# One transformer layer with compressed, windowed and forgetting attention plus MLP

A Trainium2 kernel in Tile, and a series of changes to it. Each change is traced through the code, then its result is given.

Weights arrive in pieces of 1024 columns by `nc.sync` DMAs; `Ring.split` turns each half of a piece, or in `ring2` a whole piece, into a rounded high part on ScalarE and a remainder on VectorE or GpSimd, and `mm3` sums three products of such parts on TensorE. A first loop, with the fetch before it, loads `xT`, builds the query projections and computes the row scale `r1`; the code after it builds the other projections and the compressed keys and values. A software-pipelined loop then runs the attention jobs through score, softmax, transpose and value product, with projection matmuls as filler between them. The output projection, the MLP and the final normalisation follow. Each tag has a fixed number of slots, and the eight PSUM banks are shared out as three `S`, two `T`, two `O` and one `acc`.

## The inputs

The reference program's inputs, by name, type and shape:

~~~text
x: float32 [1, 512, 1024]
g_attn: float32 [1, 1024]
w_in: float32 [1, 1024, 2848]
b_f: float32 [1, 8]
b_gate: float32 [1, 24]
cmpk_pe: float32 [1, 32, 64]
cmpk_w1: float32 [1, 2048, 256]
cmpk_b1: float32 [1, 256]
cmpk_w2: float32 [1, 256, 64]
cmpk_b2: float32 [1, 64]
cmpv_pe: float32 [1, 32, 64]
cmpv_w1: float32 [1, 2048, 256]
cmpv_b1: float32 [1, 256]
cmpv_w2: float32 [1, 256, 64]
cmpv_b2: float32 [1, 64]
g_fox: float32 [1, 512]
g_nsa: float32 [1, 512]
w_out: float32 [1, 1024, 1024]
g_mlp: float32 [1, 1024]
w_up: float32 [1, 1024, 4096]
w_down: float32 [1, 4096, 1024]
g_final: float32 [1024]
~~~

## The kernel

This version passes the check below. Parts that the changes do not touch are left out, as marked.

~~~python
import math
from collections import deque
from contextlib import ExitStack
import numpy as np
import concourse.bass as bass
import concourse.tile as tile
from concourse import mybir
F32 = mybir.dt.float32
F32R = mybir.dt.float32r
AF = mybir.ActivationFunctionType
ALU = mybir.AluOpType
P = 128
D = 1024
S = 512
NT = 4
NK = 8
DH = 64
NSTK = 20
NWARM = 10
AHEAD = 14
CMP = {1: ((0, 0),), 2: ((0, 1),), 8: ((1, 0),), 9: ((1, 1),)}
FILL = [3, 3, 2, 4, 4, 4, 4, 3, 3, 2] + [4] * 15
ON_POOL = {11, 14, 17, 19, 20} | set(range(22, 32))
BIG = 1e30
EPS = 1e-6
GELU_C = math.sqrt(2.0 / math.pi)
C_GA, C_GM, C_GF, C_GN, C_BFG, C_PEK, C_PEV, C_SEL = 0, 8, 16, 20, 24, 25, 41, 57
C_ID = 72
C_MASK = C_ID + 128
C_MC = C_MASK + 512
C_CQ = C_MC + 128
C_CK = C_CQ + 512
C_CC = C_CK + 512
C_B1 = C_CC + 128
C_B2 = C_B1 + 512
C_W2 = C_B2 + 128
C_END = C_W2 + 256
def hybrid_layer(tc, x, xT, wp, wfg, cst, gfin, out):
    nc = tc.nc
    uid = [0]
    def nm(s):
        uid[0] += 1
        return f"{s}_{uid[0]}"
    def f32(ap):
        return ap.bitcast(F32)
    stacks = {}
    def open_pool(name, side, **kw):
        stacks[name] = ExitStack()
        return stacks[name].enter_context(tc.tile_pool(name=name, bufs=1, side=side, reuse_waits="tile", **kw))
    def close_pool(*names):
        for n in names:
            stacks.pop(n).close()
# ... lines 53 to 65 left out
    psp = psum.enter_context(tc.tile_pool(name="psp", bufs=1, space=bass.MemoryType.PSUM))
    n_banks = {"S": 3, "T": 2, "O": 2, "acc": 1}
    def stk(n, dt=F32R):
        return pp.tile([P, S], dt, tag="stk", name=nm(n), bufs=NSTK)
    def big(n, dt=F32R):
        return xp.tile([P, 8, S], dt, tag="big", name=nm(n), bufs=2)
    def t6(n, shape, dt=F32):
        return atp.tile(shape, dt, tag="t6", name=nm(n), bufs=4)
    def t8(n, dt=F32R):
        return atp.tile([P, 4, S], dt, tag="t8", name=nm(n), bufs=2)
    def w2k(n, dt=F32):
        return atp.tile([P, S], dt, tag="w2", name=nm(n), bufs=4)
    def sp3(n, dt=F32):
        return atp.tile([P, S], dt, tag="sp3", name=nm(n), bufs=2)
    def bank(tag):
        return psp.tile([P, 512], F32, tag=tag, name=nm(tag), bufs=n_banks[tag])
    def sub(eng, o, a, b):
        eng.tensor_tensor(o, a, b, op=ALU.subtract)
    next_piece = [0]
    class Ring:
        def __init__(self, pool, nh, nr, parts):
            self.pool, self.nh, self.nr, self.parts = pool, nh, nr, parts
            self.raws, self.queue, self.defer, self.auto, self.more = deque(), deque(), None, 0, None
        def fetch(self, between=None):
            i = next_piece[0]
            next_piece[0] += 1
            if self.more and i % 2:
                raw = self.more()
            else:
                raw = self.pool.tile([P, 1024], F32, tag="wr", name=nm("wr"), bufs=self.nr)
            self.raws.append((i, raw))
            for k in range(2 if between else 1):
                c = slice(512 * k, 512 * k + 512) if between else slice(0, 1024)
                nc.sync.dma_start(raw[:, c], wp[i, :, c])
                if between:
                    between(k)
        def split(self):
            if not self.raws:
                self.fetch()
            i, raw = self.raws[0]
            if not self.queue or len(self.queue[-1][0]) == self.parts:
                self.queue.append(([], []))
            w = self.queue[-1]
            n = 1024 // self.parts
            c = slice(n * len(w[0]), n * len(w[0]) + n)
            hi = self.pool.tile([P, n], F32R, tag="wh", name=nm("wh"), bufs=self.nh * self.parts)
            lo = self.pool.tile([P, n], F32R, tag="wl", name=nm("wl"), bufs=self.nh * self.parts)
            w[0].append(hi)
            w[1].append(lo)
            last = len(w[0]) == self.parts
            def low():
                sub(nc.gpsimd if i in ON_POOL else nc.vector, lo, raw[:, c], f32(hi))
                while last and len(self.raws) < self.auto:
                    self.fetch()
            high = lambda: nc.scalar.activation(hi, raw[:, c], AF.Copy)
            if self.defer is None:
                high()
                low()
            else:
                self.defer.append((high, low))
            if last:
                self.raws.popleft()
        def ahead(self, n=1):
            for _ in range(n * self.parts):
                self.split()
        def piece(self):
            if not self.queue:
                self.ahead()
            return self.queue.popleft()
    ring = Ring(rp, 3, 2, 2)
    def part(w, a, n):
        k, c = divmod(a, 1024 // len(w[0]))
        return w[0][k][:, c:c + n], w[1][k][:, c:c + n]
    def mm3(ps, lh, ll, rh, rl, first, last):
        nc.tensor.matmul(ps, lh, rh, start=first, stop=False)
        nc.tensor.matmul(ps, ll, rh, start=False, stop=False)
        nc.tensor.matmul(ps, lh, rl, start=False, stop=last)
    def rsqrt(ss, scale, n, rname):
        v = cp.tile([P, n], F32, tag=f"rv{n}", name=nm("rv"), bufs=2)
        r = cp.tile([P, n], F32, tag=rname, name=nm(rname))
        t = cp.tile([P, n], F32, tag=f"rt{n}", name=nm("rt"), bufs=2)
        nc.vector.tensor_scalar(v, ss, scale, EPS, op0=ALU.mult, op1=ALU.add)
        nc.scalar.activation(t, v, AF.Ln)
        nc.scalar.activation(r, t, AF.Exp, scale=-0.5)
        nc.vector.tensor_mul(t, r, r)
        nc.vector.tensor_mul(t, t, v)
        nc.vector.tensor_scalar(t, t, -0.5, 1.5, op0=ALU.mult, op1=ALU.add)
        nc.vector.tensor_mul(r, r, t)
        return r
    warm = w2k("warm")[:, 0:P]
    nc.gpsimd.memset(warm, 0.0)
    ps = bank("acc")
    for _ in range(NWARM):
        nc.tensor.matmul(ps[:, 0:P], warm, warm, start=True, stop=True)
    c1 = cp.tile([P, C_ID], F32, name="c1")
    nc.scalar.dma_start(c1, cst[:, 0:C_ID])
    ga, gm = c1[:, C_GA:C_GA + 8], c1[:, C_GM:C_GM + 8]
    gf, gn = c1[:, C_GF:C_GF + 4], c1[:, C_GN:C_GN + 4]
    bfg = c1[0:32, C_BFG:C_BFG + 1]
    pek, pev = c1[:, C_PEK:C_PEK + 16], c1[:, C_PEV:C_PEV + 16]
    xh, xl = big("xh"), big("xl")
    raws = {}
    def load_x(k0, n):
        if k0 % 2 == 0:
            raws[k0 // 2] = t6("xr", [P, 2, S])
        raw = raws[k0 // 2][:, k0 % 2:k0 % 2 + n, :]
        nc.sync.dma_start(raw, xT[:, k0:k0 + n, :])
        for k in range(n):
            kt = k0 + k
            nc.scalar.activation(xh[:, kt, :], raw[:, k, :], AF.Copy, scale=ga[:, kt:kt + 1])
            nc.vector.scalar_tensor_tensor(xl[:, kt, :], raw[:, k, :], ga[:, kt:kt + 1], f32(xh[:, kt, :]),
                                           op0=ALU.mult, op1=ALU.subtract)
    def square_x(i):
        r = raws[i]
        nc.scalar.activation(r, r, AF.Square)
        for k in range(2):
            if i or k:
                nc.gpsimd.tensor_tensor(raws[0][:, 0, :], raws[0][:, 0, :], r[:, k, :], op=ALU.add)
    def natural_piece(banks, w, m, ks=(0, 1)):
        for k in ks:
            kt = 2 * m + k
            for tb in range(NT):
                tok = slice(tb * P, tb * P + P)
                mm3(banks[tb], xh[:, kt, tok], xl[:, kt, tok], *part(w, k * 512, 512), kt == 0, kt == 7)
    def trans_unit(ps, w, kts=range(NK)):
        for kt in kts:
            mm3(ps, *part(w, kt * P, P), xh[:, kt, :], xl[:, kt, :], kt == 0, kt == 7)
    def rope(outt, ps, tab, tb, nh, dup=False):
        w = nh * 64
        v = ps[:, 0:w].rearrange("p (h d) -> p h d", d=64)
        t1 = w2k("rt1")[:, 0:w].rearrange("p (h d) -> p h d", d=64)
        t2 = sp3("rt2")[:, 0:w].rearrange("p (h d) -> p h d", d=64)
        nc.vector.tensor_tensor(t1, v, tab[:, tb, 0, :].unsqueeze(1).to_broadcast([P, nh, 64]), op=ALU.mult)
# ... lines 199 to 203 left out
        if dup:
            t1, t2 = [t.unsqueeze(2).to_broadcast([P, nh, 2, 64]) for t in (t1, t2)]
        nc.gpsimd.tensor_tensor(outt, t1, t2, op=ALU.add)
    def q_stack(A, B, src, eng=None):
        nc.scalar.activation(A[0:64, :], src[0:64, :], AF.Copy)
        nc.scalar.activation(B[64:128, :], src[64:128, :], AF.Copy)
        sub(eng or nc.vector, A[64:128, :], src[0:64, :], f32(A[0:64, :]))
        sub(eng or nc.vector, B[0:64, :], src[64:128, :], f32(B[64:128, :]))
    def norm_row():
        ps = bank("T")
        for tb in range(NT):
            nc.tensor.transpose(ps[:, tb * P:tb * P + P], r1[:, tb:tb + 1].to_broadcast([P, P]), ident)
        nc.scalar.activation(rb, ps, AF.Copy)
    def cc(a, n):
        return c3[a][:, 0:n]
    def q_trans(pr):
        ps = bank("T")
        for tb in range(NT):
            nc.tensor.transpose(ps[:, tb * P:tb * P + P], qn[:, tb, 2 * pr:2 * pr + 2, :].rearrange("p h d -> p (h d)"), ident)
        q_stack(QS[2 * pr], QS[2 * pr + 1], ps)
    def cmp_in(which):
        pe = (pek, pev)[which]
        xf = t6("xf", [P, 16, 2, 32])
        t = XX[which]
        nc.gpsimd.memset(xf[:, :, :, 31:32], 0.0)
        for g in range(2):
            src = bass.AP(tensor=t.tensor, offset=t[:, g, 0:1].offset, ap=[list(t.ap[0]), [1, 16], [8, 31]])
            nc.vector.tensor_tensor(xf[:, :, g, 0:31], src, pe.unsqueeze(2).to_broadcast([P, 16, 31]), op=ALU.add)
        yield
        xv = xf.rearrange("p l g n -> p l (g n)")
        ch = t8("ch").rearrange("p k s -> p (k s)").rearrange("p (l c) -> p l c", l=16)
        CH.append(ch)
        nc.scalar.activation(ch[:, :, 0:64], xv, AF.Copy)
        sub(nc.vector, ch[:, :, 64:128], xv, f32(ch[:, :, 0:64]))
        yield
    cbank, cmps = {}, {}
    def cmp_first(p):
        which = p // 4
        if p % 4 == 0:
            cbank[which] = bank(("acc", "T")[which])
        ps = cbank[which][:, 0:256]
        w = ring.piece()
        for k in range(4):
            kt = 4 * (p % 4) + k
            wh, wl = part(w, 256 * k, 256)
            nc.tensor.matmul(ps, CH[which][:, kt, :], wh, start=kt == 0, stop=False)
            nc.tensor.matmul(ps, CH[which][:, kt, :], wl, start=False, stop=kt == 15)
    def cmp_bias(which):
        ps = cbank[which][:, 0:256]
        hs = hb[64 * which:64 * which + 64, :]
        t = w2k("hl")[0:64, 0:256]
        nc.scalar.activation(t, ps[64:128, :], AF.Copy)
        nc.vector.tensor_tensor(t, ps[0:64, :], t, op=ALU.add)
        nc.vector.tensor_tensor(hs, t, cc(C_B1 + 256 * which, 256)[0:64, :], op=ALU.add)
    def cmp_hidden():
        pt = bank("S")
        for k in range(2):
            nc.tensor.transpose(pt[:, P * k:P * k + P], hb[:, P * k:P * k + P], ident)
        ptv = pt[:, 0:256].rearrange("p (k w j) -> p k w j", k=2, w=2)
        nc.scalar.activation(hh, ptv[:, :, 0, :], AF.Copy)
        nc.vector.tensor_sub(hl, ptv[:, :, 0, :], f32(hh))
        for k in range(2):
            v = ptv[:, k, 1, :].rearrange("p (g n) -> p g n", g=2).unsqueeze(2).to_broadcast([P, 2, 4, 32])
            nc.scalar.activation(vhh[:, k], v, AF.Copy)
            nc.vector.tensor_sub(vhl[:, k], v, f32(vhh[:, k]))
    def cmp_second():
        pk = bank("S")
        for k in range(2):
            mm3(pk[0:64, 0:64], hh[:, k, :], hl[:, k, :], w2h[:, k, :], w2l[:, k, :], k == 0, k == 1)
        for g in range(2):
            for k in range(2):
                mm3(pk[:, 64 + 64 * g:128 + 64 * g], vhh[:, k, g].rearrange("p h n -> p (h n)"),
                    vhl[:, k, g].rearrange("p h n -> p (h n)"), w2h[:, 2 + k, :], w2l[:, 2 + k, :], k == 0, k == 1)
        kt_ = w2k("kcn")
        kc, kr, k2 = [kt_[0:64, 64 * i:64 * i + 64] for i in range(3)]
        kd = kt_[0:64, 256:384].rearrange("p (a d) -> p a d", a=2)
        vf = kt_[:, 384:512].rearrange("p (g d) -> p g d", g=2)
        nc.vector.tensor_tensor(kc, pk[0:64, 0:64], cc(C_B2, 64)[0:64, :], op=ALU.add)
        nc.vector.tensor_tensor(vf, pk[:, 64:192].rearrange("p (g d) -> p g d", g=2),
                                cc(C_B2, 128)[:, 64:128].unsqueeze(1).to_broadcast([P, 2, 64]), op=ALU.add)
        tab = cc(C_CC, 128)[0:64, :]
        nc.vector.tensor_mul(kr, kc, tab[:, 0:64])
        nc.vector.tensor_mul(k2[:, 0:32], kc[:, 32:64], tab[:, 64:96])
        nc.vector.tensor_mul(k2[:, 32:64], kc[:, 0:32], tab[:, 96:128])
        nc.vector.tensor_tensor(kd, kr.unsqueeze(1).to_broadcast([64, 2, 64]), k2.unsqueeze(1).to_broadcast([64, 2, 64]), op=ALU.add)
        nc.scalar.activation(VC[:, :, 0:64], vf, AF.Copy)
        nc.vector.tensor_sub(VC[:, :, 64:128], vf, f32(VC[:, :, 0:64]))
        cmps["kd"] = kd
    def cmp_keys():
        pt2 = bank("S")
        nc.tensor.transpose(pt2[:, 0:64], cmps["kd"].rearrange("p a d -> p (a d)"), ident[0:64, 0:64])
        pv = pt2[:, 0:64].rearrange("p (g n) -> p g n", g=2)
        nc.scalar.activation(KC[:, :, 0:32], pv, AF.Copy)
        nc.vector.tensor_sub(KC[:, :, 32:64], pv, f32(KC[:, :, 0:32]))
    def k_trans(i):
        ps = bank("S")
        for tb in range(NT):
            nc.tensor.transpose(ps[:, tb * P:tb * P + P], kn[:, tb, i].rearrange("p a d -> p (a d)"), ident)
        nc.scalar.activation(KH[i], ps, AF.Copy)
        nc.vector.tensor_sub(KL[i], ps, f32(KH[i]))
    def fg_load():
        raw = w2k("fgr").rearrange("p (k c) -> p k c", k=NK)[:, :, 0:32]
        nc.sync.dma_start(raw, wfg)
        return raw
    def fg_weights(raw):
        fgw = w2k("fgw", F32R).rearrange("p (k c) -> p k c", k=NK)
        nc.scalar.activation(fgw[:, :, 0:32], raw, AF.Copy)
        nc.vector.tensor_sub(fgw[:, :, 32:64], raw, f32(fgw[:, :, 0:32]))
        return fgw
    zl = {}
    def fg_logits(fgw):
        ps = bank("acc")
        for kt in range(NK):
            nc.tensor.matmul(ps[0:64, :], fgw[:, kt, :], xh[:, kt, :], start=kt == 0, stop=False)
            nc.tensor.matmul(ps[0:64, :], fgw[:, kt, :], xl[:, kt, :], start=False, stop=kt == 7)
        zl[0], zl[1] = w2k("zl")[0:32, :], w2k("zfg")[0:32, :]
        nc.scalar.activation(zl[0], ps[32:64, :], AF.Copy)
        nc.vector.tensor_tensor(zl[0], ps[0:32, :], zl[0], op=ALU.add)
        nc.vector.tensor_tensor(zl[1], zl[0], rb[0:32, :], op=ALU.mult)
        nc.vector.tensor_scalar(zl[1], zl[1], bfg, None, op0=ALU.add)
        nc.scalar.activation(zl[0], zl[1], AF.Exp, scale=-1.0)
    def gate_trans():
        pg = bank("T")
        for tb in range(NT):
            nc.tensor.transpose(pg[:, tb * 32:tb * 32 + 32], zl[0][:, tb * P:tb * P + P], ident[0:32, 0:32])
        pgv = pg[:, 0:128].rearrange("p (t j) -> p t j", t=NT)
        nc.vector.tensor_scalar(gt, pgv[:, :, 8:32], 1e38, 1.0, op0=ALU.min, op1=ALU.add)
        nc.vector.reciprocal(gt, gt)
    def forget_sums():
        az, cf = w2k("az")[0:8, :], w2k("cf")[0:64, :]
        nc.gpsimd.memset(cf, 0.0)
        zf = zl[1][0:8, :]
        nc.vector.scalar_tensor_tensor(az, zf, -1.0, zf, op0=ALU.mult, op1=ALU.max)
# ... lines 337 to 341 left out
        nc.vector.tensor_tensor_scan(out=cf[0:8, :], data0=ones.to_broadcast([8, S]), data1=az, initial=0.0,
                                     op0=ALU.mult, op1=ALU.add)
        yield
        nc.scalar.activation(cs, cf, AF.Copy)
        yield
        nc.vector.tensor_sub(cs[32:40, :], cf[0:8, :], f32(cs[0:8, :]))
    def kv_out(tb):
        rope(kn[:, tb], kv_banks[tb], ck, tb, 4, dup=True)
        v = kv_banks[tb][:, 256:512].rearrange("p (h d) -> p h d", d=64)
        nc.scalar.activation(VN[:, tb, :, 0:64], v, AF.Copy, scale=r1[:, tb:tb + 1])
        nc.vector.scalar_tensor_tensor(VN[:, tb, :, 64:128], v, r1[:, tb:tb + 1], f32(VN[:, tb, :, 0:64]),
                                       op0=ALU.mult, op1=ALU.subtract)
    def vf_out(tb):
        v = vf_banks[tb].rearrange("p (h d) -> p h d", d=64)
        nc.scalar.activation(VF[:, tb, :, 0:64], v, AF.Copy, scale=r1[:, tb:tb + 1])
        nc.vector.scalar_tensor_tensor(VF[:, tb, :, 64:128], v, r1[:, tb:tb + 1], f32(VF[:, tb, :, 0:64]),
                                       op0=ALU.mult, op1=ALU.subtract)
    def unit_in(i, ps):
        t = stk("xx", F32).rearrange("p (g t) -> p g t", g=2)
        pv = ps.rearrange("p (t l) -> p l t", l=2)
        rv = rb.rearrange("p (t l) -> p l t", l=2)
        for g in range(2):
            for lp in range(2):
                src = slice(g * 64, g * 64 + 64)
                nc.vector.tensor_tensor(t[lp * 64:lp * 64 + 64, g, 0:256], pv[src, lp, :], rv[src, lp, :], op=ALU.mult)
        XX.append(t)
    def gelu():
        nc.vector.tensor_mul(hu, hb, hb)
        nc.vector.scalar_tensor_tensor(hu, hu, 1.0 / 0.044715, hb, op0=ALU.add, op1=ALU.mult)
        nc.scalar.activation(hu, hu, AF.Exp, scale=-2.0 * GELU_C * 0.044715)
        nc.vector.tensor_scalar(hu, hu, 1e38, 1.0, op0=ALU.min, op1=ALU.add)
        nc.vector.reciprocal(hu, hu)
        nc.vector.tensor_mul(hb, hb, hu)
    onesc = cp.tile([P, 2], F32, name="onesc")
    nc.gpsimd.memset(onesc, 1.0)
    ones = cp.tile([8, 1], F32, name="ones")
    nc.gpsimd.memset(ones, 1.0)
    gt = cp.tile([P, NT, 24], F32, name="gt")
    cs = cp.tile([64, S], F32R, name="cs")
    KC = pp.tile([P, 2, 64], F32R, name="KC")
    VC = pp.tile([P, 2, P], F32R, name="VC")
    hh = pp.tile([P, 2, 64], F32R, name="hh")
    hl = pp.tile([P, 2, 64], F32R, name="hl")
    VN = pp.tile([P, NT, 4, P], F32R, name="VN")
    VF = fvp.tile([P, NT, 8, P], F32R, name="VF")
    c2 = cp.tile([P, C_CQ - C_ID], F32, name="c2")
    cq, ck = [stk(n, F32).rearrange("p (t a d) -> p t a d", t=NT, a=2) for n in ("cq", "ck")]
    q_banks = [bank(t) for t in ("S", "S", "O", "O")]
    ring.fetch(between=lambda k: (ring.split(), load_x(k, 1)))
    for m in range(4):
        if m == 0:
            load_x(2, 2)
            ring.fetch()
        else:
            ring.ahead()
        if m < 2:
            load_x(2 * m + 4, 2)
        for i in ((), (0,), (1, 2, 3), ())[m]:
            square_x(i)
        if m == 0:
            nc.sync.dma_start(c2, cst[:, C_ID:C_CQ])
            for i, t in enumerate((cq, ck)):
                nc.sync.dma_start(t.rearrange("p t a d -> p (t a d)"), cst[:, C_CQ + 512 * i:C_CQ + 512 * i + 512])
            fgr = fg_load()
        if m < 3:
            ring.fetch()
        natural_piece(q_banks, ring.piece(), m)
        if m == 2:
            ps = bank("acc")
            for tb in range(NT):
                nc.tensor.matmul(ps[:, 2 * tb:2 * tb + 2], raws[0][:, 0, tb * P:tb * P + P], onesc, start=True, stop=True)
            r1 = rsqrt(ps[:, 0:8].rearrange("p (t a) -> p t a", a=2)[:, :, 0], 1.0 / D, NT, "r1")
    ident, maskn = c2[:, 0:128], c2[:, 128:640]
    mc = c2[:, 640:768].rearrange("p (t n) -> p t n", t=NT)
    ring.auto = 4
    ring.more = lambda: t6("wx", [P, 1024])
    ring.fetch()
    ring.ahead()
    rb = xp.tile([P, S], F32, name="rb")
    for t, eng in ((cq, nc.vector), (ck, nc.gpsimd)):
        v = t.rearrange("p t a d -> p t (a d)")
        eng.tensor_tensor(v, v, r1.unsqueeze(2).to_broadcast([P, NT, P]), op=ALU.mult)
    c3 = {}
    for c, n, i in ((C_CC, 128, 0), (C_B2, 128, 0), (C_W2, 256, 1), (C_B1, 256, 1), (C_B1 + 256, 256, 2)):
        c3[c] = atp.tile([P, P * (i + 1)], F32, tag=f"sp{i}", name=nm("c3"), bufs=2)
        nc.sync.dma_start(c3[c][:, 0:n], cst[:, c:c + n])
    ring.ahead()
    fgw = fg_weights(fgr)
    qn = t8("qn", F32).rearrange("p t (h d) -> p t h d", d=64)
    QS = [stk("qs") for h in range(8)]
    hbu = stk("hbu", F32)
    hb, hu = hbu[:, 0:256], hbu[:, 256:512]
    w2hl = stk("w2hl").rearrange("p (a k d) -> p a k d", a=2, k=4)
    w2h, w2l = w2hl[:, 0], w2hl[:, 1]
    w2v = cc(C_W2, 256).rearrange("p (k d) -> p k d", k=4)
    XX, CH = [], []
    for tb in range(NT):
        rope(qn[:, tb], q_banks[tb], cq, tb, 8)
    ps = bank("acc")
    trans_unit(ps, ring.piece())
    norm_row()
    ring.ahead()
    unit_in(0, ps)
    for _ in cmp_in(0):
        pass
    ring.ahead()
    ps = bank("T")
    trans_unit(ps, ring.piece())
    unit_in(1, ps)
    ring.ahead()
    q_trans(0)
    fg_logits(fgw)
    q_trans(1)
    F2 = [[pp.tile([P, S], F32R, name=f"f2{n}{p}") for n in "qk"] for p in range(2)]
    t = w2k("f2c")
    nc.gpsimd.memset(t, 0.0)
    for p in range(2):
        o = slice(64 - 64 * p, 128 - 64 * p)
        nc.gpsimd.tensor_copy(F2[p][1][o, :], t[o, :])
    for p in range(2):
        o = 64 - 64 * p
        nc.gpsimd.memset(t[o:o + 2, :], 1.0)
        nc.gpsimd.tensor_copy(F2[p][0][o:o + 64, :], t[o:o + 64, :])
    kv_banks = [bank(t) for t in ("S", "S", "O", "O")]
    sums = forget_sums()
    for m in range(4):
        w = ring.piece()
        natural_piece(kv_banks, w, m, (0,))
        ring.split()
        if m < 2:
            q_trans(2 + m)
        if m == 1:
            next(cin)
        natural_piece(kv_banks, w, m, (1,))
        ring.split()
        cmp_first(2 * m)
        if m < 3:
            ring.ahead()
        cmp_first(2 * m + 1)
        if m % 2 == 1:
            cmp_bias(m // 2)
        if m < 3:
            ring.ahead()
        if m == 0:
            cin = cmp_in(1)
            next(cin)
        if m == 1:
            gate_trans()
            nc.scalar.activation(w2h, w2v, AF.Copy)
            sub(nc.vector, w2l, w2v, f32(w2h))
        next(sums, None)
    kn = t8("kn", F32).rearrange("p t (h a d) -> p t h a d", a=2, d=64)
    vf_banks = [bank(t) for t in ("acc", "S", "T", "T")]
    vhh, vhl = [stk(n).rearrange("p (k g h n) -> p k g h n", k=2, g=2, h=4) for n in ("vhh", "vhl")]
    KH = [stk("kh") for i in range(4)]
    KL = [stk("kl") for i in range(4)]
    ring.ahead()
    kv_out(0)
    kv_out(1)
    natural_piece(vf_banks, ring.piece(), 0)
    ring.ahead()
    kv_out(2)
    kv_out(3)
    ring.ahead()
    gelu()
    ring.more, ring.auto = None, 2
    natural_piece(vf_banks, ring.piece(), 1)
    next(sums, None)
    ring.ahead()
    w = ring.piece()
    natural_piece(vf_banks, w, 2, (0,))
    k_trans(0)
    natural_piece(vf_banks, w, 2, (1,))
    cmp_hidden()
    w = ring.piece()
    natural_piece(vf_banks, w, 3, (0,))
    k_trans(2)
    cmp_second()
    natural_piece(vf_banks, w, 3, (1,))
    cmp_keys()
    for tb in range(NT):
        vf_out(tb)
    def cmp_scores(g, qq):
        if qq == 0:
            cmp_p[g] = []
            cmps["cs"] = stk("cs", F32)
        pc, both = cmp_p[g], cmps["cs"]
        if True:
            ps = bank("S")
            for a in range(2):
                qb = 2 * qq + a
                for h in range(4):
                    c = (a * 4 + h) * 64
                    nc.tensor.matmul(ps[:, c:c + 64], QS[4 * g + h][:, qb * P:qb * P + P], KC[:, g, :],
                                     start=True, stop=True)
            pv = ps.rearrange("p (a h j n) -> p a h j n", a=2, h=4, j=2)
            s = both[:, 256 * qq:256 * qq + 256].rearrange("p (a h n) -> p a h n", a=2, h=4)
            for a in range(2):
                nc.vector.tensor_tensor(s[:, a], pv[:, a, :, 0, :], mc[:, 2 * qq + a, :].unsqueeze(1).to_broadcast([P, 4, 32]), op=ALU.add)
                nc.vector.tensor_tensor(s[:, a], pv[:, a, :, 1, :], s[:, a], op=ALU.add)
            m = cp.tile([P, 8], F32, tag="cm", name=nm("cm"), bufs=2)
            sv = s.rearrange("p a h n -> p (a h) n")
            nc.vector.tensor_reduce(m, sv, axis=mybir.AxisListType.X, op=ALU.min)
            nc.vector.tensor_scalar(m, m, 1e20, None, op0=ALU.min)
            nc.vector.tensor_tensor(sv, sv, m.unsqueeze(2).to_broadcast([P, 8, 32]), op=ALU.subtract)
            nc.scalar.activation(s, s, AF.Exp, scale=-1.0)
            pc.append((s, sv, m))
    def cmp_norm(g, qq):
        s, sv, m = cmp_p[g][qq]
        if True:
            nc.vector.tensor_reduce(m, sv, axis=mybir.AxisListType.X, op=ALU.add)
            nc.vector.tensor_scalar(m, m, 0.5, None, op0=ALU.max)
            nc.vector.reciprocal(m, m)
            gv = gt[:, 2 * qq:2 * qq + 2, 12 * g:12 * g + 12].rearrange("p a (h c) -> p a h c", c=3)[:, :, :, 0]
            mv = m.rearrange("p (a h) -> p a h", a=2)
            nc.vector.tensor_tensor(mv, mv, gv, op=ALU.mult)
            nc.vector.tensor_tensor(sv, sv, m.unsqueeze(2).to_broadcast([P, 8, 32]), op=ALU.mult)
    def cmp_trans(pc):
        pt = bank("T")
        for qb in range(NT):
            nc.tensor.transpose(pt[:, qb * P:qb * P + P], pc[qb // 2][0][:, qb % 2].rearrange("p h n -> p (h n)"), ident)
        ch = stk("pch")
        cl = stk("pcl")
        nc.scalar.activation(ch, pt, AF.Copy)
        nc.vector.tensor_sub(cl, pt, f32(ch))
        return ch, cl
    cmp_p, cmp_t, o_bank = {}, {}, {}
    class Job:
        def __init__(self, q, kh, kl, v, bias, gate):
            self.q, self.q2, self.kh, self.kl, self.v, self.bias, self.gate = q, q, kh, kl, v, bias, gate
        def score(self, i):
            w = P * (i + 1)
            if i == 0:
                self.ps, self.p, self.st = [], [], []
            if i != 1:
                self.sb = bank("S")
            ps = self.sb[:, P:P + w] if i == 1 else self.sb[:, 0:w]
            qs = slice(i * P, i * P + P)
            nc.tensor.matmul(ps, self.q[:, qs], self.kh[:, 0:w], start=True, stop=False)
            nc.tensor.matmul(ps, self.q2[:, qs], self.kl[:, 0:w], start=False, stop=True)
            self.ps.append(ps)
        def soft(self, i):
            self.p.append(atp.tile([P, P * (i + 1)], F32, tag=f"sp{i}", name=nm("sp"), bufs=2))
            self.st.append(atp.tile([P, 3], F32, tag="st", name=nm("st"), bufs=16))
            m, den = self.st[i][:, 0:1], self.st[i][:, 1:2]
            nc.vector.tensor_tensor_reduce(out=self.p[i], in0=self.ps[i], in1=self.bias(i), scale=1.0, scalar=1e35,
                                           op0=ALU.add, op1=ALU.min, accum_out=m)
            nc.scalar.activation(self.p[i], self.p[i], AF.Exp, bias=m, scale=-1.0, accum_out=den)
        def norm(self, i):
            den, rs = self.st[i][:, 1:2], self.st[i][:, 2:3]
            nc.vector.reciprocal(rs, den)
            g = 1.0 if self.gate is None else self.gate(i)
            nc.gpsimd.tensor_scalar(self.p[i], self.p[i], rs, g, op0=ALU.mult, op1=ALU.mult)
        def trans(self, i):
            if i == 0:
                self.th = t6("pth", [P, 13 * P], F32R)
                self.tl = t6("ptl", [P, 13 * P], F32R)
                self.pt = []
            n = i + 1
            if i != 1:
                self.tb = bank("T")
            pt = self.tb[:, P:3 * P] if i == 1 else self.tb[:, 0:P * n]
            for j in range(n):
                nc.tensor.transpose(pt[:, j * P:j * P + P], self.p[i][:, j * P:j * P + P], ident)
            self.pt.append(pt.rearrange("p (n c) -> p n c", n=n))
        def blocks(self, t, i):
            if i == 0:
                return t[:, 0:P].unsqueeze(1)
            return bass.AP(tensor=t.tensor, offset=t[:, i * P:i * P + 1].offset,
                           ap=[list(t.ap[0]), [3 * P, i + 1], [1, P]])
        def hi(self, i):
            nc.scalar.activation(self.blocks(self.th, i), self.pt[i], AF.Copy)
        def lo(self, i):
            sub(nc.vector, self.blocks(self.tl, i), self.pt[i], self.blocks(f32(self.th[:, :]), i))
        def pv(self, o, part, first, last):
            t = (self.th, self.tl)[part]
            for j in range(NT):
                nc.tensor.matmul(o[:, j * P:S], self.v(j), t[:, 4 * j * P:(3 * j + NT) * P],
                                 start=first and part == 0 and j == 0, stop=last and part == 1 and j == NT - 1)
    class Out:
        def __init__(self, y, g):
            self.y, self.g, self.acc, self.t = y, g, None, {}
        def copy(self, h, o):
            self.t[h] = w2k("ot")[0:64, :]
            nc.scalar.activation(self.t[h], o[64:128, :], AF.Copy)
        def add(self, h, o):
            if h % 2 == 0:
                self.o = w2k("oo")
            r = slice(64 * (h % 2), 64 * (h % 2) + 64)
            nc.vector.tensor_tensor(self.o[r, :], o[0:64, :], self.t.pop(h), op=ALU.add)
# ... lines 632 to 637 left out
            def rest():
                if pr > 0:
                    (nc.vector if pr == 3 else nc.gpsimd).tensor_tensor(t, t, self.acc, op=ALU.add)
                nc.vector.scalar_tensor_tensor(self.y[1][:, pr, :], o, g, f32(self.y[0][:, pr, :]),
                                               op0=ALU.mult, op1=ALU.subtract)
                self.acc = t
            return rest
        def head(self, h, o):
            self.copy(h, o)
            self.add(h, o)
            if h % 2 == 1:
                self.pair(h)()
        def r(self, rname):
            ps = bank("T")
            for tb in range(NT):
                nc.tensor.matmul(ps[:, 2 * tb:2 * tb + 2], self.acc[:, tb * P:tb * P + P], onesc, start=True, stop=True)
            return rsqrt(ps[:, 0:8].rearrange("p (t a) -> p t a", a=2)[:, :, 0], 1.0 / 512, NT, rname)
    nsa = Out([t8("yTn", F32R) for _ in range(2)], gn)
    TQ, TK = {}, {}
# ... lines 657 to 681 left out
            def gate(i, h=h, br=br):
                return gt[:, i, 3 * h + 1 + br:3 * h + 2 + br]
# ... lines 684 to 687 left out
        def __init__(self, h):
            self.h, self.gate, self.bias = h, None, lambda i: nbias[i]
            self.v = lambda j: VF[:, j, h, :]
# ... lines 691 to 701 left out
            def keys():
                nc.sync.dma_start(f32(self.kh[o, :]), f32(self.kh[r, :]))
                sub(nc.gpsimd, self.kl[r, :], tk[r, :], f32(self.kh[r, :]))
# ... lines 705 to 708 left out
    def wout_unit(ps, y, w, kts, tok, half):
        for kt in kts:
            mm3(ps, y[0][:, kt, tok], y[1][:, kt, tok], *part(w[kt // 2], 512 * (kt % 2), 512), kt == 0, kt == 3)
    def tokens(tb):
        return slice(tb * P, tb * P + P)
    NJ = 16
# ... lines 715 to 732 left out
    def all_units():
        for i in range(8):
            yield from pair_unit(i)
        yield from nsa_units()
    units = all_units()
    def fill(n=1):
        for _ in range(int(n)):
            next(units, None)
    heads = []
    def finish(h):
        g = h // 4
        r = slice(32 * (h % 4), 32 * (h % 4) + 32)
        for k in range(2):
            nc.tensor.matmul(o_bank[h], VC[r, g, :], cmp_t[g][k][r, :], start=False, stop=k == 1,
                             tile_position=(32 * (h % 4), 0))
        heads.append((nsa, h, o_bank[h]))
# ... lines 749 to 764 left out
    for s in range(n + 1):
        new = jobs[s] if s < n else None
        old = jobs[s - 1] if s > 0 else None
        ready, heads[:] = list(heads), []
        if s == NJ + 2:
            y = big("yTf")
            fc["fox"] = Out([y[:, 0:4, :], y[:, 4:8, :]], gf)
        last = jobs[s - 2] if s > 1 else None
        if new:
            new.score(0)
# ... lines 775 to 782 left out
        fill(FILL[s] > 0)
        if last:
            last.lo(3)
        if old:
            old.norm(3)
# ... lines 788 to 803 left out
        for to, h, o in ready:
            to.add(h, o)
        if last:
            pv(s - 2, 0)
        if AHEAD <= s < NJ + 8 - 2:
# ... lines 809 to 817 left out
        fill(FILL[s] > 1)
        if s == NJ + 2:
            fc["rn"] = nsa.r("rn")
        fill(FILL[s] > 2)
        if old:
            old.trans(3)
            old.hi(3)
        for a, b in opt:
            b()
        for g, qq in CMP.get(s - 1, ()):
            cmp_norm(g, qq)
        if last:
            pv(s - 2, 1)
        for g, qq in CMP.get(s, ()):
            cmp_scores(g, qq)
        if s < 2:
            k_trans(1 + 2 * s)
        if s in (4, 10):
            cmp_t[s // 8] = cmp_trans(cmp_p[s // 8])
        if s == 5:
            finish(0)
            finish(1)
    jobs[n - 1].lo(3)
    fox = fc["fox"]
    for to, h, o in heads:
        to.head(h, o)
    heads.clear()
    for a, b in later:
        a()
        b()
    ring.defer, ring.auto = None, 0
    everything.__exit__(None, None, None)
    wf = [ring.piece() for _ in range(2)]
    fill(4)
    banks = [bank(t) for t in ("S", "S", "S", "acc")]
    for c in range(12):
        if c == 3:
# ... lines 855 to 861 left out
    h1 = hp.tile([P, NT, D], F32, name="h1")
    ssh = cp.tile([P, NT, 2], F32, name="ssh")
    up = open_pool("up", "right")
    uh = up.tile([P, NK, S], F32R, name="uh")
    ul = up.tile([P, NK, S], F32R, name="ul")
    def wout_evac(ps, tb, half):
        cols = slice(512 * half, 512 * half + 512)
        nc.vector.scalar_tensor_tensor(h1[:, tb, cols], ps, rf[:, tb:tb + 1], fc["xr"][:, tb, cols], op0=ALU.mult, op1=ALU.add)
        jk = up.tile([P, S], F32, tag="jk", name=nm("jk"), bufs=2)
        nc.scalar.activation(jk, h1[:, tb, cols], AF.Square, accum_out=ssh[:, tb, half:half + 1])
    def mlp_in(kt):
        ps = bank("T")
        for tb in range(NT):
            nc.tensor.transpose(ps[:, tb * P:tb * P + P], h1[:, tb, kt * P:kt * P + P], ident)
        nc.scalar.activation(uh[:, kt, :], ps, AF.Copy, scale=gm[:, kt:kt + 1])
        nc.vector.scalar_tensor_tensor(ul[:, kt, :], ps, gm[:, kt:kt + 1], f32(uh[:, kt, :]),
                                       op0=ALU.mult, op1=ALU.subtract)
    def up_mm(ps, w, kts):
        for kt in kts:
            mm3(ps, *part(w, kt * P, P), uh[:, kt, :], ul[:, kt, :], kt == 0, kt == 7)
    for tb in range(NT):
        wout_unit(banks[tb], fox.y, wf, (3,), tokens(tb), 0)
    wf = [ring.piece() for _ in range(2)]
    for tb in range(NT):
        ps = bank("OOTS"[tb])
# ... lines 887 to 897 left out
    early = []
    for i, t in enumerate(("acc", "S", "S")):
        w = ring.piece()
        ps = bank(t)
        early.append((w, ps))
# ... lines 903 to 910 left out
    def mlp_piece():
        return (ring if next_piece[0] % 9 < 3 else ring2).piece()
    ssum = cp.tile([P, NT], F32, name="ssum")
    nc.vector.tensor_tensor(ssum, ssh[:, :, 0], ssh[:, :, 1], op=ALU.add)
    r2 = rsqrt(ssum, 1.0 / D, NT, "r2")
    r2s = cp.tile([P, NT], F32, name="r2s")
    nc.vector.tensor_mul(r2s, r2, r2)
    gfb = mp.tile([P, D], F32, name="gfb")
    nc.sync.dma_start(gfb, gfin.to_broadcast([P, D]))
    sso = cp.tile([P, NT, 2], F32, name="sso")
    ss1 = cp.tile([P, NT], F32, name="ss1")
    tags = ["S", "O", "T", "S", "acc", "O", "S", "T"]
    un = [0]
    def nbank():
        un[0] += 1
        return bank(tags[un[0] % 8])
    for e in range(8):
        ah = mp.tile([P, 4, S], F32R, tag="ah", name=nm("ah"), bufs=2)
        al = mp.tile([P, 4, S], F32R, tag="al", name=nm("al"), bufs=2)
        for f in range(4):
# ... lines 931 to 936 left out
            t = mp.tile([P, S], F32, tag="mt", name=nm("mt"), bufs=2)
            a = mp.tile([P, S], F32, tag="ma", name=nm("ma"), bufs=2)
# ... lines 939 to 943 left out
        for tb in range(NT):
# ... lines 945 to 950 left out
            for half in range(2):
# ... lines 952 to 955 left out
                if e == 7:
                    jo = mp.tile([P, S], F32, tag="mt", name=nm("jo"), bufs=2)
                    nc.scalar.activation(jo, h1[:, tb, cols], AF.Square, accum_out=sso[:, tb, half:half + 1])
            if e == 7:
                nc.vector.tensor_tensor(ss1[:, tb:tb + 1], sso[:, tb, 0:1], sso[:, tb, 1:2], op=ALU.add)
                r3 = rsqrt(ss1[:, tb:tb + 1], 1.0 / D, 1, f"r3{tb}")
                for half in range(2):
                    cols = slice(512 * half, 512 * half + 512)
                    ob = mp.tile([P, S], F32, tag="ob", name=nm("ob"), bufs=4)
# ... lines 965 to 973 left out
    def kmajor(w):
        n = w.shape[1]
        k = 1024 // n
        return [w[m * k * P:(m + 1) * k * P].reshape(k, P, n).transpose(1, 0, 2).reshape(P, k * n)
                for m in range(w.shape[0] // (k * P))]
# ... lines 979 to 1015 left out
    def tab(pos):
        ang = pos.astype(np.float32)[:, None] * inv[None, :]
        co, si = np.cos(ang), np.sin(ang)
        return np.concatenate([co, co, -si, si], 1).astype(np.float32)
# ... lines 1020 to 1034 left out
def _arrays(i):
    x = np.ascontiguousarray(i["x"][0])
    wp, wfg = _pieces(i["w_in"][0], i["cmpk_w1"][0], i["cmpv_w1"][0], i["w_out"][0], i["w_up"][0], i["w_down"][0])
    return {
        "x_d": x,
        "xT_d": np.ascontiguousarray(x.T.reshape(NK, P, S).transpose(1, 0, 2)),
        "wp_d": wp,
        "wfg_d": wfg,
        "cst_d": _consts(i),
        "gfin_d": np.ascontiguousarray(i["g_final"].reshape(1, D)),
    }
def kernel(**inputs):
    import concourse.bacc as bacc
    from concourse.bass_utils import run_bass_kernel_spmd
    arrays = _arrays({k: np.asarray(v) for k, v in inputs.items()})
    nc = bacc.Bacc("TRN2", target_bir_lowering=False, num_devices=1)
    args = [nc.dram_tensor(k, a.shape, F32, kind="ExternalInput").ap() for k, a in arrays.items()]
    o = nc.dram_tensor("out_d", (S, D), F32, kind="ExternalOutput").ap()
    with tile.TileContext(nc) as tc:
        hybrid_layer(tc, *args, o)
    r = run_bass_kernel_spmd(nc, [arrays], core_ids=[0])
    return r.results[0]["out_d"].reshape(1, S, D)
~~~

## The check

Each version is built for the chip and then run in the instruction-level simulator with its race detector on. The run must end, and the outputs must be finite and agree with the reference within bounds. A version can fail by a data race (a PSUM bank conflict among them), a semaphore race, a deadlock, NaN or inf, wrong values, a read of memory that it has not written, or a refusal by the build. The simulator fills memory that was never written with NaN and refuses most reads of bytes that still belong to an earlier tile. Tile gives a tile its slot at its first write; tiles of one tag take their slots in the order in which the code first writes them, while other ready work may be reordered; a deadlock over slots is found when the kernel is built.

## Change 1, to the kernel above

~~~diff
--- before.py
+++ after.py
@@ -396,8 +396,7 @@
             ring.ahead()
         if m < 2:
             load_x(2 * m + 4, 2)
-        for i in ((), (0,), (1, 2, 3), ())[m]:
-            square_x(i)
+        square_x(m)
         if m == 0:
             nc.sync.dma_start(c2, cst[:, C_ID:C_CQ])
             for i, t in enumerate((cq, ck)):
~~~

The change calls `square_x(m)` once in each pass of the first loop, in place of the uneven schedule that made all four calls in passes one and two. Two things are to be checked: whether each `square_x(i)` overwrites `raws[i]` only after `load_x` has read it for `xh` and `xl`, and whether `raws[0][:, 0, :]` holds all the squares when the `onesc` matmuls read it.

`load_x` fills `raws[0]` inside the opening `ring.fetch(between=...)`, `raws[1]` and `raws[2]` by `load_x(2, 2)` and `load_x(4, 2)` in pass zero, and `raws[3]` by `load_x(6, 2)` in pass one. Each call also traces its own reads for `xh` and `xl`. In every pass `square_x(m)` stands later in the code than the load of `raws[m]`, so the in-place `AF.Square` is ordered behind those reads, and `xh` and `xl` stay right.

The `onesc` matmuls stand under `if m == 2:`, after `square_x(2)`. At that point `raws[0][:, 0, :]` sums feature tiles 0 to 5, which is 768 of the 1024 features. `square_x(3)` is called in pass three, so its two additions are ordered behind the reads of those matmuls.

`rsqrt` still scales the sum by `1.0 / D`. With features of even size, `r1` is too large by sqrt(4/3), about 1.15. That factor enters `cq`, `ck`, `rb` and the scales in `kv_out` and `vf_out`, so queries, keys and values are all too large and the output is wrong.

Verdict: it gives wrong values.

Result: the version gave wrong values.

~~~text
output 0 (1, 512, 1024): relative error 2.029e-01 (under 2e-2 is asked for); farthest at (0, 338, 752): 8.911054611206055 for -17.403396606445312
~~~

## Change 2, to the kernel above

~~~diff
--- before.py
+++ after.py
@@ -513,14 +513,18 @@
     k_trans(0)
     natural_piece(vf_banks, w, 2, (1,))
     cmp_hidden()
+    k_trans(1)
     w = ring.piece()
     natural_piece(vf_banks, w, 3, (0,))
     k_trans(2)
     cmp_second()
+    k_trans(3)
     natural_piece(vf_banks, w, 3, (1,))
+    vf_out(0)
+    vf_out(1)
     cmp_keys()
-    for tb in range(NT):
-        vf_out(tb)
+    vf_out(2)
+    vf_out(3)
     def cmp_scores(g, qq):
         if qq == 0:
             cmp_p[g] = []
~~~

The change adds `k_trans(1)` and `k_trans(3)` before the job loop, which still calls them, and spreads the `vf_out` calls around `cmp_keys()`. Two things are to be checked: whether the added `bank("S")` tiles get slots while `vf_banks` and the compression steps hold theirs, and whether the twice-written `KH` and `KL` tiles hold the right keys at every read.

Tag `S` has three banks. `vf_banks` holds one until `vf_out(1)`; the other two serve `k_trans(0)`, `cmp_hidden`, `k_trans(1)`, `k_trans(2)`, `cmp_second` and `k_trans(3)` in turn, and `cmp_keys` now comes after `vf_out(1)`. Each call traces the readers of its bank before the next call asks for one. The key tiles come from `stk`: eight `QS`, `hbu`, `w2hl`, `vhh`, `vhl` and eight key tiles make 20, equal to `NSTK`; `cq`, `ck` and both `xx` tiles have had their readers before. In the loop the rewrites take no new slot, and after `k_trans(3)` there the same key tiles are live as before. Every wait therefore looks back to earlier code. Each bank tile fills a whole 2 KiB bank, so these transposes leave the open `vf_banks` groups alone. The moved `vf_out` calls still follow the `kt == 7` matmuls.

All four `kv_out` calls fill `kn` before the first `k_trans`. The loop still calls `k_trans(1)` and `k_trans(3)`, which keeps `kn` live as long as in the version it starts from, with the same `S` order there. Both passes copy and subtract the same `kn[:, tb, i]`, so the second stores the same bits. A read of `KH` or `KL` on either side of the rewrite gets the right keys.

Verdict: it passes the check.

Result: the version passed the check.

## Change 3, to the kernel above

~~~diff
--- before.py
+++ after.py
@@ -442,12 +442,13 @@
     norm_row()
     ring.ahead()
     unit_in(0, ps)
-    for _ in cmp_in(0):
-        pass
-    ring.ahead()
+    cin = cmp_in(0)
+    next(cin)
     ps = bank("T")
     trans_unit(ps, ring.piece())
     unit_in(1, ps)
+    next(cin)
+    ring.ahead()
     ring.ahead()
     q_trans(0)
     fg_logits(fgw)
~~~

The change splits `cmp_in(0)` into two `next(cin)` steps around the second `trans_unit`, and moves one `ring.ahead()` after that unit. Two things are to be checked: whether the `t6` slots suffice while `xf` stays live beside the prefetched `wx` tiles, and whether `ring.piece()` still hands the second `trans_unit` its intended piece with `wh` and `wl` slots to spare.

Before the first `next(cin)`, `ring.raws` holds pieces 7, 8 and 9. With `ring.more` set, odd pieces lie in `t6`, so `wx` tiles 7 and 9 and then `xf` take three of its four slots; piece 5 was split earlier. No `fetch` stands between the two `next(cin)` calls. The second one traces both readers of `xf`, which frees it. The two `ring.ahead()` calls then fetch piece 10 into `wr`, beside piece 8 and in the slot of the split piece 6, and piece 11 into `t6`. All these slots are free or freed by earlier code.

The queue holds pieces 5 and 6 when the second `trans_unit` calls `ring.piece()`, so it gets piece 5, the one after the piece 4 that the first unit took. `wh` and `wl` have six slots each, room for three pieces. Pieces 7 and 8 take the slots that 4 and 5 leave, and the `kv_banks` loop begins with 6, 7 and 8 queued.

`cmp_in(0)` reads `XX[0]`, appended by `unit_in(0, ps)`. Its second step appends `CH[0]` before `cmp_first(0)` reads it, and no code follows its second `yield`.

Verdict: it passes the check.

Result: the version passed the check.

## Change 4, to the kernel above

~~~diff
--- before.py
+++ after.py
@@ -296,7 +296,7 @@
         nc.scalar.activation(KC[:, :, 0:32], pv, AF.Copy)
         nc.vector.tensor_sub(KC[:, :, 32:64], pv, f32(KC[:, :, 0:32]))
     def k_trans(i):
-        ps = bank("S")
+        ps = bank("SOOO"[i])
         for tb in range(NT):
             nc.tensor.transpose(ps[:, tb * P:tb * P + P], kn[:, tb, i].rearrange("p a d -> p (a d)"), ident)
         nc.scalar.activation(KH[i], ps, AF.Copy)
@@ -388,29 +388,32 @@
     cq, ck = [stk(n, F32).rearrange("p (t a d) -> p t a d", t=NT, a=2) for n in ("cq", "ck")]
     q_banks = [bank(t) for t in ("S", "S", "O", "O")]
     ring.fetch(between=lambda k: (ring.split(), load_x(k, 1)))
-    for m in range(4):
-        if m == 0:
-            load_x(2, 2)
-            ring.fetch()
-        else:
-            ring.ahead()
-        if m < 2:
-            load_x(2 * m + 4, 2)
-        for i in ((), (0,), (1, 2, 3), ())[m]:
-            square_x(i)
-        if m == 0:
-            nc.sync.dma_start(c2, cst[:, C_ID:C_CQ])
-            for i, t in enumerate((cq, ck)):
-                nc.sync.dma_start(t.rearrange("p t a d -> p (t a d)"), cst[:, C_CQ + 512 * i:C_CQ + 512 * i + 512])
-            fgr = fg_load()
-        if m < 3:
-            ring.fetch()
-        natural_piece(q_banks, ring.piece(), m)
-        if m == 2:
-            ps = bank("acc")
-            for tb in range(NT):
-                nc.tensor.matmul(ps[:, 2 * tb:2 * tb + 2], raws[0][:, 0, tb * P:tb * P + P], onesc, start=True, stop=True)
-            r1 = rsqrt(ps[:, 0:8].rearrange("p (t a) -> p t a", a=2)[:, :, 0], 1.0 / D, NT, "r1")
+    load_x(2, 2)
+    ring.fetch()
+    ring.ahead()
+    load_x(4, 2)
+    square_x(0)
+    ring.fetch()
+    load_x(6, 2)
+    ring.ahead()
+    ring.fetch()
+    nc.sync.dma_start(c2, cst[:, C_ID:C_CQ])
+    for i, t in enumerate((cq, ck)):
+        nc.sync.dma_start(t.rearrange("p t a d -> p (t a d)"), cst[:, C_CQ + 512 * i:C_CQ + 512 * i + 512])
+    fgr = fg_load()
+    square_x(1)
+    square_x(2)
+    natural_piece(q_banks, ring.piece(), 0)
+    ring.ahead()
+    square_x(3)
+    natural_piece(q_banks, ring.piece(), 1)
+    ring.fetch()
+    natural_piece(q_banks, ring.piece(), 2)
+    ps = bank("acc")
+    for tb in range(NT):
+        nc.tensor.matmul(ps[:, 2 * tb:2 * tb + 2], raws[3][:, 0, tb * P:tb * P + P], onesc, start=True, stop=True)
+    r1 = rsqrt(ps[:, 0:8].rearrange("p (t a) -> p t a", a=2)[:, :, 0], 1.0 / D, NT, "r1")
+    natural_piece(q_banks, ring.piece(), 3)
     ident, maskn = c2[:, 0:128], c2[:, 128:640]
     mc = c2[:, 640:768].rearrange("p (t n) -> p t n", t=NT)
     ring.auto = 4
~~~

The change moves three of the `k_trans` banks from `S` to `O`, unrolls and reorders the first loop, and points the `onesc` matmuls at `raws[3]`. Two things are to be checked: whether `k_trans` can take `O` banks without conflict with `kv_banks` and `o_bank`, and whether `raws[3][:, 0, :]` holds the sum of all squares when `r1` is computed.

`kv_banks` takes both `O` banks, and `kv_out(2)` and `kv_out(3)` read them before `k_trans(2)` asks for one. `k_trans(1)` and `k_trans(3)` follow at `s` 0 and 1, and each traces its copy and subtract at once. `pv(s - 2, 0)` stands under `if last:`, which starts at `s` 2. The two `O` slots therefore pass on in code order.

`square_x` still adds every square into `raws[0][:, 0, :]`. `raws[3][:, 0, :]` holds only the squares of feature tile 6, which is 128 features, while `rsqrt` scales by `1.0 / D`. The sum is about an eighth of the right one, so `r1` is about 2.83 times too large.

`norm_row` copies `r1` into `rb`, `unit_in` multiplies by it, and the compression carries the factor into `hb`. `gelu` takes `AF.Exp` of -0.0714 · (hb³ + 22.4 · hb), which overflows fp32 below hb of about -10.1. Entries below about -3.6 under the right `r1` now pass that point, the unscaled `pe` and bias terms aside, and `hu`, the second half of `hbu`, receives inf. The next line's `ALU.min` with 1e38 would clamp it, but `hu` already holds inf by then, and the wrong `r1` would still spoil the output.

Verdict: it produces NaN or inf.

Result: the version produced NaN or inf.

~~~text
NonfiniteError: dt.float32@hbu_68_361_set+256:[[512, 128], [1, 256]]_acted has 8 nonfinite elements, 0.0244140625%
~~~
